# A change to a kernel

A Trainium2 kernel in raw Bass. Each change is traced through the code before it is run; then its result is given, and at the end why.

## The inputs

From the reference program:

~~~python
D_MODEL = 1024
BATCH = 1
SEQ = 128
DEPTH = 1
DEC_BATCH = 1
DEC_SEQ = 1024
PAST_LEN = 128
GRID_W = 64
N_DIR = 2
N_DN_HEADS = 8
DN_HEAD_DIM = 128
D_DN = N_DN_HEADS * DN_HEAD_DIM
D_RG = 1024
N_RG_BLOCKS = 8
RG_BLOCK = D_RG // N_RG_BLOCKS
D_MIX = D_DN + D_RG
CONV_W = 4
CONV_PAD_L = 2
CONV_PAD_R = CONV_W - 1 - CONV_PAD_L
CHUNK = 64
RG_C = 8.0
EPS = 1e-6
OFF_Z = 3 * D_DN
OFF_B = 4 * D_DN
OFF_A = OFF_B + N_DIR * N_DN_HEADS
OFF_RX = OFF_A + N_DIR * N_DN_HEADS
OFF_RG = OFF_RX + D_RG
D_IN = OFF_RG + D_RG
kernel_name = 'hybrid_deltanet_rglru_diffusion_step'
_drawn_inputs = setup_inputs
def setup_inputs(seed: int = 0) -> dict:
    key = jax.random.key(seed)
    ks = jax.random.split(key, 23)
    f32 = jnp.float32
    nrm = lambda k, shape, s: s * jax.random.normal(k, shape, f32)
    L = DEPTH
    dt = jnp.exp(jax.random.uniform(ks[14], (L, N_DIR, N_DN_HEADS), f32, math.log(1e-3), math.log(1e-1)))
    u = jax.random.uniform(ks[22], (L, N_DIR, D_RG), f32, 0.9, 0.999)
    log_sig = jnp.log(u) / RG_C
    return {
        'x_prompt': nrm(ks[0], (BATCH, SEQ, D_MODEL), 1.0),
        'x_sample': nrm(ks[1], (DEC_BATCH, DEC_SEQ, D_MODEL), 1.0),
        'state_delta': nrm(ks[2], (DEC_BATCH, L, N_DIR, N_DN_HEADS, DN_HEAD_DIM, DN_HEAD_DIM), 0.3),
        'state_rglru': nrm(ks[3], (DEC_BATCH, L, N_DIR, D_RG), 0.5),
        'c': nrm(ks[4], (DEC_BATCH, D_MODEL), 1.0),
        'c_ctx': nrm(ks[5], (D_MODEL,), 1.0),
        'ada_w': nrm(ks[6], (L, D_MODEL, 3 * D_MODEL), D_MODEL ** -0.5),
        'ada_b': nrm(ks[7], (L, 3 * D_MODEL), 0.02),
        'pre_norm_w': 1.0 + nrm(ks[8], (L, D_MODEL), 0.02),
        'post_norm_w': 1.0 + nrm(ks[9], (L, D_MODEL), 0.02),
        'w_in': nrm(ks[10], (L, D_MODEL, D_IN), D_MODEL ** -0.5),
        'w_out': nrm(ks[11], (L, D_MIX, D_MODEL), D_MIX ** -0.5),
        'dn_conv_w': nrm(ks[12], (L, CONV_W, 3 * D_DN), CONV_W ** -0.5),
        'dn_a_log': jnp.log(jax.random.uniform(ks[13], (L, N_DIR, N_DN_HEADS), f32, 1.0, 16.0)),
        'dn_dt_bias': dt + jnp.log(-jnp.expm1(-dt)),
        'dn_norm_w': 1.0 + nrm(ks[15], (L, DN_HEAD_DIM), 0.02),
        'rg_conv_w': nrm(ks[16], (L, CONV_W, D_RG), CONV_W ** -0.5),
        'rg_conv_b': nrm(ks[17], (L, D_RG), 0.01),
        'rg_w_r': nrm(ks[18], (L, N_DIR, N_RG_BLOCKS, RG_BLOCK, RG_BLOCK), RG_BLOCK ** -0.5),
        'rg_b_r': nrm(ks[19], (L, N_DIR, D_RG), 0.01),
        'rg_w_i': nrm(ks[20], (L, N_DIR, N_RG_BLOCKS, RG_BLOCK, RG_BLOCK), RG_BLOCK ** -0.5),
        'rg_b_i': nrm(ks[21], (L, N_DIR, D_RG), 0.01),
        'rg_lam': log_sig - jnp.log(-jnp.expm1(log_sig)),
    }
def setup_inputs(seed=0):
    import zlib
    import numpy as np
    out = dict(_drawn_inputs(seed))
    spreads = {}
    factors = {'state_delta': 4.599,
     'state_rglru': 5.957,
     'post_norm_w': 15.892,
     'dn_norm_w': 27.297,
     'rg_conv_b': 3.656,
     'rg_b_r': 44.057,
     'rg_b_i': 8.0}
    for name, (base, spread) in spreads.items():
        noise = np.random.default_rng([zlib.crc32(name.encode()), seed]).standard_normal(out[name].shape)
        drawn = base * np.exp(spread * noise) if base else spread * noise
        out[name] = __import__('jax').numpy.asarray(drawn.astype(out[name].dtype))
    for name, factor in factors.items():
        out[name] = (out[name] * factor).astype(out[name].dtype)
    return out
~~~

## The kernel

This version passes the check below. Parts that the changes do not touch are left out, as marked.

~~~python
import math
from contextlib import ExitStack
import numpy as np
import concourse.bass as bass
from concourse import mybir
ALU = mybir.AluOpType
ACT = mybir.ActivationFunctionType
AX = mybir.AxisListType
F32 = mybir.dt.float32
F32R = mybir.dt.float32r
P = 128
D = 1024
# ... lines 13 to 39 left out
        self.sem, self.before, self.per_head = sem, before, per_head
    def at(self, head, n):
        return head * self.per_head + (self.before + n)
# ... lines 43 to 61 left out
def hybrid_layer(nc, x_prompt, x_sample, state_delta, state_rglru, c, c_ctx, ada_w, ada_b, pre_norm_w,
# ... lines 63 to 66 left out
    with ctx:
# ... lines 68 to 94 left out
        at, off = {}, 0
# ... lines 96 to 211 left out
        w_loaded = [Count(sem("w_loaded0"), 4, 3), Count(sem("w_loaded1"), 5, 3)]
        w_hi_made = Count(sem("w_hi_made"), 9, 6)
        w_lo_made = Count(sem("w_lo_made"), 9, 6)
# ... lines 215 to 316 left out
        def _(sp):
# ... lines 318 to 334 left out
            def load_w(slot, src):
                sp.dma_start(w_raw[:, slot], src).then_inc(w_loaded[slot].sem, 16)
# ... lines 337 to 545 left out
        def _(pe):
# ... lines 547 to 592 left out
            def split_product(out, first, last, slot, k, cols):
                pe.matmul(out, w_hi[:, slot, k], hT_hi[:, k, cols], start=first, stop=False)
                pe.matmul(out, w_hi[:, slot, k], hT_lo[:, k, cols], start=False, stop=False)
                return pe.matmul(out, w_lo[:, slot, k], hT_hi[:, k, cols], start=False, stop=last)
# ... lines 597 to 610 left out
            def project_first(tile):
                pe.wait_ge(w_lo_made.sem, tile + 2)
# ... lines 613 to 619 left out
            def project(first, count, b):
                for u in range(first, first + count):
                    j, g, k = u // 24, u % 24 // 8, u % 8
                    n = u // 8
                    if u % 24 == 0:
                        pe.wait_ge(w_lo_made.sem, w_lo_made.at(b, j + 1))
                    if k == 0:
                        if n == 0:
                            pe.wait_ge(proj_taken.sem, proj_taken.prev(b, 18))
                        elif n == 1:
                            pe.wait_ge(gate_tanh.sem, gate_tanh.at(b, 12))
                        elif n == 14:
                            pe.wait_ge(gate_tanh.sem, gate_tanh.next(b, 3))
                        elif n >= 15:
                            pe.wait_ge(proj_taken.sem, proj_taken.at(b, n))
                        else:
                            pe.wait_ge(proj_taken.sem, proj_taken.at(b, n - 1))
                    o, w = GROUPS[g]
                    mm = split_product(proj_bank(n)[:, 0:w], k == 0, k == KT - 1, j % 2, k, slice(o, o + w))
                    if k == KT - 1:
                        mm.then_inc(projected.sem, 1)
            pe.wait_ge(w_lo_made.sem, 1)
            project_ba(0)
            pe.wait_ge(w_lo_made.sem, 2)
# ... lines 644 to 691 left out
            def phase_a(b, first=False):
# ... lines 693 to 699 left out
                project(48 if first else IN_SCAN, 3, b)
# ... lines 701 to 703 left out
                for f, bank in enumerate(SCORE_BANKS):
# ... lines 705 to 710 left out
                    mm.then_inc(scored.sem, 1)
                    if f == 2:
                        project(51 if first else IN_SCAN + 3, 5, b)
                if first:
                    project(56, 32, b)
                else:
                    project(IN_SCAN + 8, 80 - IN_SCAN, b)
                pe.wait_ge(silued.sem, silued.at(b, 5))
                pe.wait_ge(scores_taken.sem, scores_taken.next(b, 28))
                pe.wait_ge(turn_taken.sem, turn_taken.next(b, 12))
                turn(v_conv, (2, 3, 4))
                if not first:
                    turn_o(b)
                project(88, 24, b)
                pe.wait_ge(wg_in.sem, wg_in.next(b, 4) * 16)
                pe.wait_ge(conv_done.sem, conv_done.at(b, 3))
                for i in range(3):
                    gate(i, b)
                pe.wait_ge(turn_taken.sem, turn_taken.next(b, 21))
                turn(qT, (2, 3, 4))
                project(112, 8, b)
            def q32(d, b, first_unit, units):
                pe.wait_ge(unblocked.sem, unblocked.at(b, d + 1))
                project(first_unit, units, b - 1)
                for c in range(NCH):
                    for n in range(2):
                        k, r = 2 * n + d, 2 * n + 1 - d
                        mm = pe.matmul(banks[Q32_BANKS[d][n]][blk(r), BLK * c:BLK * c + BLK], nmat[blk(k), NCH * d + c, blk(r)],
                                       diagonals(d)[1][blk(k), NCH * d + c, :], start=True, stop=True)
                        if c == NCH - 1:
                            mm.then_inc(Q_done.sem, 1)
            def join32(d, b, first_unit, units):
                pe.wait_ge(Q_taken.sem, Q_taken.at(b, 2 * d + 2))
                project(first_unit, units, b - 1)
                for c in range(NCH):
                    for n in range(2):
                        k, r = 2 * n + d, 2 * n + 1 - d
                        bank, diagonal = banks[JOIN32_BANKS[d][n]], diagonals(d)[0][blk(r), NCH * d + c, :]
                        mm = pe.matmul(bank[blk(k), BLK * c:BLK * c + BLK], Q32[blk(r), c, :], diagonal, start=True, stop=True)
                        if n == d:
                            mm = pe.matmul(bank[blk(r), BLK * c:BLK * c + BLK], diagonal, Q32[blk(r), c, :], start=True, stop=True)
                        if c == NCH - 1:
                            mm.then_inc(dZ_done.sem, 1)
            def q64(d, b, first_unit, units):
                own, other = HALVES[d], HALVES[1 - d]
                pe.wait_ge(dZ_taken.sem, dZ_taken.at(b, 3 * d + 3))
                pe.wait_ge(Zt_placed.sem, Zt_placed.at(b, 2 * d + 2))
                project(first_unit, units, b - 1)
                for bank, (first, n) in zip(Q64_BANKS[d], PARTS):
                    for i in range(n):
                        m = NCH * d + first + i
                        mm = pe.matmul(banks[bank][other, 64 * i:64 * i + 64], nmat[own, m, other], Zt[own, m, own],
                                       start=True, stop=True)
                    mm.then_inc(Q_done.sem, 1)
            def join64(d, b, first_unit, units):
                own, other = HALVES[d], HALVES[1 - d]
                pe.wait_ge(Z_placed.sem, Z_placed.at(b, 4 * d + 4))
                pe.wait_ge(Q_taken.sem, Q_taken.at(b, 6 + 2 * d))
                project(first_unit, units, b - 1)
                for p, (bank, (first, n)) in enumerate(zip(JOIN64_BANKS[d], PARTS)):
                    for i in range(n):
                        mm = pe.matmul(banks[bank][own, 64 * i:64 * i + 64], Q64[other, first + i, :],
                                       Z[other, NCH * d + first + i, other], start=True, stop=True)
                    mm.then_inc(dZ_done.sem, 1)
            def later_gate(i, b):
                d, of_input, (o, n) = i // 6, i % 6 // 3, GROUPS[i % 3]
                pe.wait_ge(gate_tanh.sem, gate_tanh.at(b, i - 1 if i == 3 else i))
                pe.matmul(gate_bank(i)[:, 0:n], wg[:, 2 * of_input + d], xf[:, o:o + n], start=True, stop=True)\
                  .then_inc(gated.sem, 1)
# ... lines 780 to 802 stand in the diff
                def fill(count):
                    if not last:
                        project(cursor[0], count, b)
                    cursor[0] += count
                def gate_product(k, half):
                    mm = pe.matmul(banks[half][0:2, :], silu_c_late[:, :, k], adaw_gate[:, k, 512 * half:512 * half + 512],
                                   start=(k == 0), stop=(k == KT - 1))
                    if k == KT - 1:
                        mm.then_inc(gate_done, 1)
                pe.wait_ge(dZ_taken.sem, dZ_taken.at(b, 10))
                if last:
                    pe.wait_ge(gate_in, 16 * 4)
                for step in range(NCH):
                    chunk = (step, step if step == 0 else NCH - step)
                    if step:
                        for d in range(DIRS):
                            if step == 1:
                                pe.wait_ge(S_in.sem, S_in.at(b, 2) * 16)
                            else:
                                pe.wait_ge(S_made.sem, S_made.at(b, 2 * step - 2 + d + 1))
                            pe.matmul(banks[2 + d][:, 0:P], kT[:, col(chunk[d]):col(chunk[d]) + P], S[:, d],
                                      start=True, stop=True).then_inc(KS_done.sem, 1)
                        for d in range(DIRS):
                            pe.wait_ge(o_made.sem, o_made.at(b, 1 if step == 1 else 2 * step - 2 + d))
                            pe.matmul(banks[6 + d][:, 0:P], qT[:, col(chunk[d]):col(chunk[d]) + P], S[:, d],
                                      start=True, stop=True).then_inc(qS_done.sem, 1)
                        fill(1)
                        if last and step == 1:
                            pe.wait_ge(proj_taken.sem, proj_taken.prev(b, 18))
                        if last:
                            gate_product(step - 1, 0)
                    for d in range(DIRS):
                        if step:
                            pe.wait_ge(rhs_made.sem, rhs_made.at(b, 2 * step - 2 + d + 1))
                        rhs = rhs_v[:, d] if step else vtok[:, 0]
                        pe.matmul(banks[2 + d][:, P:2 * P], Z[:, d * NCH + chunk[d]], rhs, start=True, stop=True)\
                          .then_inc(solved.sem, 1)
                    fill(1)
                    if step < 2:
                        later_gate(10 + step, b)
                    if last and step == 1:
                        pe.wait_ge(gate_tanh.sem, gate_tanh.at(b, 12))
                    if last and step:
                        gate_product(step - 1, 1)
                    if step < NCH - 1:
                        for d in range(DIRS):
                            pe.wait_ge(vnew_made.sem, vnew_made.at(b, 4 * step + d + 1))
                            if step == 1 and d == 0:
                                pe.wait_ge(S_made.sem, S_made.at(b, 2))
                            pe.matmul(banks[4 + d][:, 0:P], ktok[:, chunk[d]], vd[:, d], start=True, stop=True)\
                              .then_inc(S_done.sem, 1)
                    fill(SCAN_FILLS[step] - (2 if step else 1))
                    for d in range(DIRS):
                        pe.wait_ge(vnew_made.sem, vnew_made.at(b, 4 * step + (2 if step < NCH - 1 else 0) + d + 1))
                        if step:
                            pe.wait_ge(qS_taken.sem, qS_taken.at(b, 2 * step - 2 + d + 1))
                        pe.matmul(banks[6 + d if step else 6][:, P:2 * P], decay[:, d * NCH + chunk[d]], vt[:, d],
                                  start=(step > 0 or d == 0), stop=(step > 0 or d == 1)).then_inc(stepped.sem, 1)
            phase_a(-1, first=True)
            for h in range(HEADS - 1):
                joins(h)
                scan(h)
                phase_a(h)
            joins(HEADS - 1, last=True)
            scan(HEADS - 1, last=True)
            turn_o(HEADS - 1)
            pe.wait_ge(oz_made.sem, oz_made.at(HEADS - 1, 4))
            pe.wait_ge(rg_scanned.sem, rg_scanned.at(HEADS - 1, 6))
            pe.transpose(banks[7][0:16, 0:P], hc[:, 244:260], ident).then_inc(states_turned, 1)
# ... lines 872 to 894 left out
        def _(act):
# ... lines 896 to 915 left out
            def high_w(slot, loaded):
                act.wait_ge(w_loaded[slot].sem, loaded)
                act.activation(w_hi[:, slot], w_raw[:, slot], ACT.Copy).then_inc(w_hi_made.sem, 1)
            high_w(1, 16)
# ... lines 920 to 938 left out
            for g in range(len(GROUPS)):
# ... lines 940 to 943 left out
                if g == 0:
                    high_w(0, 16)
# ... lines 946 to 951 left out
            def take_projection(n, b):
                j, g = n // 3, n % 3
                o, w = GROUPS[g]
                act.wait_ge(projected.sem, projected.at(b, n + 1))
                if j < 4:
                    if g == 0:
                        act.wait_ge(conv_done.sem, conv_done.at(b, j + 1))
                    act.activation(raw[:, j % 2, 2 + o:2 + o + w], proj_bank(n)[:, 0:w], ACT.Copy).then_inc(proj_taken.sem, 1)
                else:
                    if g == 0 and j == 4:
                        act.wait_ge(oz_made.sem, oz_made.at(b, 4))
                    elif g == 0:
                        act.wait_ge(rg_out_made.sem, rg_out_made.at(b, 2))
                    act.activation((sz, sg)[j - 4][:, o:o + w], proj_bank(n)[:, 0:w], ACT.Copy).then_inc(proj_taken.sem, 1)
# ... lines 966 to 968 left out
            high_w(1, 32)
# ... lines 970 to 976 left out
            high_w(0, 32)
# ... lines 978 to 985 left out
            high_w(1, 48)
# ... lines 987 to 991 left out
            high_w(0, 48)
# ... lines 993 to 1000 left out
                d, of_input, (o, n) = i // 6, i % 6 // 3, GROUPS[i % 3]
                to, bias = (RC, bi_h) if of_input else (late_rate if d else RA, br_h)
                act.wait_ge(gated.sem, gated.at(b, i + 1))
                act.activation(to[:, o:o + n], gate_bank(i)[:, 0:n], ACT.Tanh, scale=0.5, bias=bias[:, d:d + 1])\
                   .then_inc(gate_tanh.sem, 1)
            def gain_root(d, b):
                act.wait_ge(rg_u_made.sem, rg_u_made.at(b, d + 1))
                act.activation(RB, RB, ACT.Sqrt, scale=0.25).then_inc(rg_root.sem, 1)
            def exp_decay(m, b):
                if m == 0:
                    act.wait_ge(head_cols_made.sem, head_cols_made.next(b, 1))
                if m % NCH == 0:
                    act.wait_ge(masked.sem, masked.next(b, m // NCH + 1))
                act.activation(Zt[:, m], Zt[:, m], ACT.Exp, bias=hcv["ncum"][:, m // NCH, m % NCH:m % NCH + 1])\
                   .then_inc(decay_exped.sem, 1)
            def phase_a(b, first=False):
                for n in range(3):
                    act.wait_ge(turned.sem, turned.next(b, n + 1))
                    ps = banks[2 + n]
                    act.activation(ktok[:, 3 * n:3 * n + 3], ps[:, 0:3 * P].rearrange("p (c d) -> p c d", d=P),
                                   ACT.Copy).then_inc(turn_taken.sem, 1)
                    for i in range(3):
                        c1 = 3 * n + i
                        act.activation(k_squares[:, P * c1:P * c1 + P], ps[:, P * i:P * i + P], ACT.Square,
                                       accum_out=hcc["ssk"][:, c1:c1 + 1]).then_inc(turn_taken.sem, 1)
                if first:
                    for m in range(INST):
                        exp_decay(m, b)
                else:
                    take_projection(4, b)
                    act.wait_ge(o_made.sem, o_made.at(b, 17))
                    act.wait_ge(rg_out_made.sem, rg_out_made.at(b, 1))
                    square_o(b)
                act.wait_ge(ss_done.sem, ss_done.next(b, 1))
                act.activation(hcc["rkinv"], hcc["ssk"], ACT.Sqrt).then_inc(rk_root.sem, 1)
                if not first:
                    take_projection(5, b)
                act.wait_ge(proj_taken.sem, proj_taken.at(b, 6))
                act.wait_ge(rg_out_made.sem, rg_out_made.at(b, 1))
                act.activation(v_conv, raw[:, 1, 0:TW], ACT.Copy, scale=convw[:, 0, bd(b + 17, 1)]).then_inc(v_begun.sem, 1)
                take_projection(6, b)
                act.wait_ge(scores_taken.sem, scores_taken.next(b, 28))
                for q in range(4):
                    act.activation(block_in[blk(q), 0:NCH, :], nmat[blk(q), 0:NCH, blk(q)], ACT.Copy).then_inc(block_copied.sem, 1)
                if not first:
                    act.wait_ge(o_meaned.sem, o_meaned.at(b, 1))
                    act.activation(hcc["rstd"], hcc["rstd"], ACT.Sqrt).then_inc(o_rooted.sem, 1)
                high_w(1, (w_loaded[1].at(b, 2) if not first else 4) * 16)
                take_projection(7, b)
                act.wait_ge(conv_done.sem, conv_done.at(b, 4))
                act.activation(v_conv, v_conv, ACT.Silu, scale=2.0).then_inc(silued.sem, 1)
                take_projection(8, b)
                high_w(0, w_loaded[0].at(b, 3) * 16)
                for n in (9, 10):
                    take_projection(n, b)
                act.wait_ge(rk_root.sem, rk_root.next(b, 1))
                for n in range(3):
                    act.wait_ge(turned.sem, turned.next(b, 3 + n + 1))
                    for i in range(3):
                        c1 = 3 * n + i
                        act.activation(vtok[:, c1], banks[2 + n][:, P * i:P * i + P], ACT.Copy,
                                       scale=hcc["rkinv"][:, c1:c1 + 1]).then_inc(turn_taken.sem, 1)
                take_projection(11, b)
                high_w(1, w_loaded[1].at(b, 3) * 16)
                for n in (12, 13):
                    take_projection(n, b)
                act.wait_ge(head_cols_made.sem, head_cols_made.next(b, 4))
                if not first:
                    act.wait_ge(o_turned.sem, o_turned.at(b, 3))
# ... lines 1070 to 1075 stand in the diff
                    act.wait_ge(turned.sem, turned.next(b, 6 + n + 1))
                    for i in range(3):
# ... lines 1078 to 1084 stand in the diff
                act.activation(RC, RA, ACT.Square).then_inc(rg_t_made.sem, 1)
            def joins(b, last=False):
                def place_Zt(d):
                    act.wait_ge(unblocked.sem, unblocked.at(b, d + 1))
                    m = head_part(d)
                    for q in (2 * d, 2 * d + 1):
                        act.activation(Zt[blk(q), m, blk(q)], diagonals(d)[1][blk(q), m, :], ACT.Copy).then_inc(Zt_placed.sem, 1)
                def take_join32(d):
                    m = head_part(d)
                    for n in range(2):
                        k, r, bank = 2 * n + d, 2 * n + 1 - d, banks[JOIN32_BANKS[d][n]]
                        act.wait_ge(dZ_done.sem, dZ_done.at(b, 2 * d + n + 1))
                        act.activation(Z[blk(k), m, blk(r)], bank[blk(k), 0:NCH * BLK].rearrange("p (c i) -> p c i", i=BLK),
                                       ACT.Copy).then_inc(dZ_taken.sem, 1)
                        if n == d:
                            act.activation(Zt[blk(r), m, blk(k)], bank[blk(r), 0:NCH * BLK].rearrange("p (c i) -> p c i", i=BLK),
                                           ACT.Copy).then_inc(dZ_taken.sem, 1)
                def take_join64(d):
                    own, other = HALVES[d], HALVES[1 - d]
                    for p, (bank, (first, n)) in enumerate(zip(JOIN64_BANKS[d], PARTS)):
                        act.wait_ge(dZ_done.sem, dZ_done.at(b, 5 + 2 * d + p))
                        act.activation(Z[own, head_part(d, first, n), other],
                                       banks[bank][own, 0:64 * n].rearrange("p (c i) -> p c i", i=64), ACT.Copy).then_inc(dZ_taken.sem, 1)
                act.wait_ge(Zt_cleared.sem, Zt_cleared.at(b, 1))
                place_Zt(0)
                place_Zt(1)
# ... lines 1111 to 1137 stand in the diff
                for step in range(NCH):
                    chunk = (step, step if step == 0 else NCH - step)
                    for to, scale in ((vd, "Pdec"), (vt, "Pk")):
                        if to is vd and step == NCH - 1:
                            continue
                        for d in range(DIRS):
                            act.wait_ge(solved.sem, solved.at(b, 2 * step + d + 1))
                            c1 = slice(chunk[d], chunk[d] + 1)
                            act.activation(to[:, d], banks[2 + d][:, P:2 * P], ACT.Copy, scale=hcv[scale][:, d, c1])\
                               .then_inc(vnew_made.sem, 1)
                    if step == 0:
                        act.wait_ge(rg_u_made.sem, rg_u_made.at(b, 2))
                        take_gate(9, b)
                        take_gate(10, b)
                    if step == 1:
                        take_gate(11, b)
                    if not last:
                        for m in range(DECAYS_TO[step], DECAYS_TO[step + 1]):
                            exp_decay(m, b)
                    if step == 2 and not last:
                        high_w(1, w_loaded[1].at(b, 1) * 16)
                    if step == 4:
                        gain_root(1, b)
                    done[1] += SCAN_FILLS[step]
                    while 8 * (done[0] + 1) <= done[1]:
                        if not last and done[0] < 4:
                            take_projection(done[0], b)
                        done[0] += 1
                    if step in (5, 6):
                        x = (sz, sg)[step - 5]
                        act.activation(x, x, ACT.Silu).then_inc(silued.sem, 1)
                if not last:
                    act.wait_ge(conv_done.sem, conv_done.at(b, 1))
                    act.wait_ge(KS_done.sem, KS_done.at(b, 16))
                    act.activation(kT, k_conv, ACT.Silu, scale=2.0).then_inc(silued.sem, 1)
                    high_w(0, w_loaded[0].at(b, 2) * 16)
                    act.wait_ge(conv_done.sem, conv_done.at(b, 2))
                    act.wait_ge(qS_done.sem, qS_done.at(b, 16))
                    act.activation(qT, q_conv, ACT.Silu, scale=2.0).then_inc(silued.sem, 1)
                else:
                    act.wait_ge(o_made.sem, o_made.at(b, 17))
                    act.wait_ge(rg_out_made.sem, rg_out_made.at(b, 1))
                    square_o(b)
            def first_gate(i, b):
                o, n = GROUPS[i]
                act.wait_ge(gated.sem, gated.next(b, i + 1))
                act.activation(RA[:, o:o + n], banks[i % 2][:, 0:n], ACT.Tanh, scale=0.5, bias=br_h[:, 0:1])\
                   .then_inc(gate_tanh.sem, 1)
            def first_decay(b):
                act.wait_ge(gate_tanh.sem, gate_tanh.next(b, 3))
                act.activation(RB, RA, ACT.Tanh, scale=nc8_h[:, 0:1], bias=nc8_h[:, 0:1]).then_inc(rg_t_made.sem, 1)
                act.wait_ge(rg_t_made.sem, rg_t_made.next(b, 1))
                act.activation(RA, RA, ACT.Exp, scale=c8_h[:, 0:1], bias=c8_h[:, 0:1]).then_inc(rg_t_made.sem, 1)
            phase_a(-1, first=True)
            with act.Fori(0, HEADS - 1) as h:
                joins(h)
                scan(h)
                phase_a(h)
            joins(HEADS - 1, last=True)
            scan(HEADS - 1, last=True)
            act.wait_ge(o_meaned.sem, o_meaned.at(HEADS - 1, 1))
            act.activation(hcc["rstd"], hcc["rstd"], ACT.Sqrt).then_inc(o_rooted.sem, 1)
            def high_part(buf, n, loaded):
                act.wait_ge(ot_in[buf], loaded)
                if not isinstance(n, int) or n >= 2:
                    act.wait_ge(y_done, n - 1)
                act.activation(ot_hi[:, buf], ot[:, buf], ACT.Copy).then_inc(ot_hi_made, 1)
            def y_tile(buf, n):
                act.wait_ge(y_done, n + 1)
# ... lines 1207 to 1232 left out
        def _(dve):
# ... lines 1234 to 1269 left out
            def low_w(slot, made):
                dve.wait_ge(w_hi_made.sem, made)
                dve.tensor_tensor(w_lo[:, slot], w_raw[:, slot], w_hi[:, slot].bitcast(F32), ALU.subtract)\
                   .then_inc(w_lo_made.sem, 1)
            low_w(1, 1)
# ... lines 1275 to 1298 left out
            for g in range(len(GROUPS)):
# ... lines 1300 to 1305 left out
                if g == 0:
                    low_w(0, 2)
# ... lines 1308 to 1318 left out
            low_w(1, 3)
# ... lines 1320 to 1355 left out
            low_w(0, 4)
# ... lines 1357 to 1371 left out
            low_w(1, 5)
# ... lines 1373 to 1376 left out
            low_w(0, 6)
# ... lines 1378 to 1427 left out
            def phase_a(b, first=False):
                if not first:
                    conv(2, xf, b + 1, 2)
                    low_w(0, w_lo_made.at(b, 3))
# ... lines 1432 to 1449 left out
                            dve.wait_ge(decay_exped.sem, decay_exped.next(b, m + 1))
                            dve.scalar_tensor_tensor(nmat[:, m], ps[:, i, 0], neg_Pk[:, d, 2 * f + i:2 * f + i + 1],
                                                     Zt[:, m], ALU.mult, ALU.mult).then_inc(scores_taken.sem, 1)
                    for d in range(DIRS):
                        dve.tensor_tensor(dview[:, d, cs], ps[:, :, 1], Zt_rows[:, d, cs], ALU.mult).then_inc(scores_taken.sem, 1)
                dve.wait_ge(scores_taken.sem, scores_taken.next(b, 28))
                for q in range(4):
                    r = slice(BLK * q, BLK * q + BLK)
                    own.later(dve.transpose(block_in[r, NCH:INST, :], nmat[r, NCH:INST, r]))
                if not first:
                    mean_o(b)
                dve.wait_ge(v_begun.sem, v_begun.next(b, 1))
                for t in range(1, 4):
                    conv(3, v_conv, b + 1, t)
                low_w(1, w_lo_made.at(b, 4))
                if not first:
                    norm_o(b)
                dve.wait_ge(block_copied.sem, block_copied.next(b, 4))
                own.settle()
                own(dve.transpose(sub[1].rearrange("p (c r) -> p c r", c=BLK), sub[0].rearrange("p (m c) -> p c m", c=BLK)))
                own(dve.memset(sub[1][:, 0:SQ:BLK + 1], 1.0))
                for k in range(1, BLK - 1):
                    if k == 4:
                        low_w(0, w_lo_made.at(b, 5))
                    if k == 10 and not first:
                        rg_piece("gate", 0, b)
                    if k == 17:
                        low_w(1, w_lo_made.at(b, 6))
                    if k == 14 and not first:
                        gate_o(b)
                    rows = BLK - 1 - k
                    tmp = view("sub_tmp", 0, rows * k).rearrange("p (a b) -> p a b", b=k)
                    own(dve.scalar_tensor_tensor(tmp, X[:, k + 1:, k:k + 1].to_broadcast([P, rows, k]), 1.0,
                                                 X[:, k:k + 1, 0:k].to_broadcast([P, rows, k]), ALU.mult, ALU.mult))
                    own(dve.scalar_tensor_tensor(X[:, k + 1:, 0:k], X[:, k + 1:, 0:k], 1.0, tmp, ALU.mult, ALU.add))
                if not first:
                    dve.wait_ge(prompt_S_stored.sem, prompt_S_stored.at(b, 1) * 16)
                dve.transpose(sub[0].rearrange("p (m b) -> p b m", b=BLK), X.rearrange("p a b -> p b a"))\
                   .then_inc(unblocked.sem, 1)
                dve.transpose(sub[2].rearrange("p (m a) -> p a m", a=BLK), X).then_inc(unblocked.sem, 1)
            def joins(b, last=False):
                def place_Z(d):
                    m = head_part(d)
                    for q in range(4):
                        dve.tensor_copy(Z[blk(q), m, blk(q)], diagonals(d)[0][blk(q), m, :]).then_inc(Z_placed.sem, 1)
                def take_q32(d):
                    for n in range(2):
                        r = 2 * n + 1 - d
                        dve.wait_ge(Q_done.sem, Q_done.at(b, 2 * d + n + 1))
                        dve.tensor_copy(Q32[blk(r), :, :], banks[Q32_BANKS[d][n]][blk(r), 0:NCH * BLK].rearrange("p (c i) -> p c i", i=BLK))\
                           .then_inc(Q_taken.sem, 1)
                def take_q64(d):
                    other = HALVES[1 - d]
                    for p, (bank, (first, n)) in enumerate(zip(Q64_BANKS[d], PARTS)):
                        dve.wait_ge(Q_done.sem, Q_done.at(b, 5 + 2 * d + p))
                        dve.tensor_copy(Q64[other, first:first + n, :],
                                        banks[bank][other, 0:64 * n].rearrange("p (c i) -> p c i", i=64)).then_inc(Q_taken.sem, 1)
                dve.wait_ge(unblocked.sem, unblocked.at(b, 2))
                rg_piece("u", 0, b)
                take_q32(0)
                take_q32(1)
                place_Z(0)
                place_Z(1)
                take_q64(0)
                rg_piece("ix", 0, b)
                take_q64(1)
                rg_piece("bx", 0, b)
                rg_piece("scan", 0, b)
# ... lines 1518 to 1529 stand in the diff
            def scan(b, last=False):
                def background(step):
                    if step == 2:
                        rg_piece("ix", 1, b)
                    if step == 5:
                        rg_piece("bx", 1, b)
                    if step == 6:
                        rg_piece("scan", 1, b)
                        dve.wait_ge(rg_scanned.sem, rg_scanned.at(b, 6))
                    if step == 7:
                        rg_piece("sum", 0, b)
                    if not last:
                        if step == 3:
                            low_w(1, w_lo_made.at(b, 2))
                        for j, t in TAPS[step]:
                            if t == 0 and j == 1:
                                dve.wait_ge(proj_taken.sem, proj_taken.prev(b, 12))
                            elif t == 0:
                                dve.wait_ge(proj_taken.sem, proj_taken.at(b, 3))
                            conv(j, (k_conv, q_conv, xf)[j], b + 1, t)
                    if step == NCH - 1 and last:
                        rg_piece("gate", 0, b)
                dve.wait_ge(head_cols_made.sem, head_cols_made.at(b, 4))
                for step in range(NCH):
                    chunk = (step, step if step == 0 else NCH - step)
                    if step:
                        for d in range(DIRS):
                            dve.wait_ge(KS_done.sem, KS_done.at(b, 2 * step - 2 + d + 1))
                            c1 = slice(chunk[d], chunk[d] + 1)
                            dve.scalar_tensor_tensor(rhs_v[:, d], banks[2 + d][:, 0:P], hcv["negeG"][:, d, c1],
                                                     vtok[:, chunk[d]], ALU.mult, ALU.add).then_inc(rhs_made.sem, 1)
                        for d in range(DIRS):
                            ch, c1 = chunk[d], slice(chunk[d], chunk[d] + 1)
                            dve.wait_ge(qS_done.sem, qS_done.at(b, 2 * step - 2 + d + 1))
                            if step <= 4:
                                dve.tensor_scalar(o_tok[:, ch], banks[6 + d][:, 0:P], hcv["negeG"][:, d, c1], None,
                                                  ALU.mult).then_inc(qS_taken.sem, 1)
                            else:
                                if d == 0:
                                    dve.wait_ge(o_made.sem, o_made.at(b, 2 * step - 1))
                                dve.scalar_tensor_tensor(o_tok[:, ch], banks[6 + d][:, 0:P], hcv["negeG"][:, d, c1],
                                                         o_tok[:, ch], ALU.mult, ALU.add).then_inc(qS_taken.sem, 1)
                    if step < NCH - 1:
                        background(step)
                    if step == 0:
                        for d in range(DIRS):
                            dve.wait_ge(S_done.sem, S_done.at(b, d + 1))
                            dve.tensor_copy(S_new[:, d], banks[4 + d][:, 0:P]).then_inc(S_made.sem, 1)
                        dve.wait_ge(stepped.sem, stepped.at(b, 2))
                        dve.tensor_scalar(o_tok[:, 0], banks[6][:, P:2 * P], -1.0, None, ALU.mult).then_inc(o_made.sem, 1)
                        continue
                    if step < NCH - 1:
                        for d in range(DIRS):
                            dve.wait_ge(S_done.sem, S_done.at(b, 2 * step + d + 1))
                            if step == 1:
                                dve.wait_ge(S_in.sem, S_in.at(b, 2) * 16)
                            else:
                                dve.wait_ge(S_made.sem, S_made.at(b, 2 * step - 2 + d + 1))
                            ch = chunk[d]
                            dve.scalar_tensor_tensor(S[:, d], S[:, d], hcv["gl"][:, d, ch:ch + 1], banks[4 + d][:, 0:P],
                                                     ALU.mult, ALU.add).then_inc(S_made.sem, 1)
                    for d in range(DIRS):
                        ch = chunk[d]
                        dve.wait_ge(stepped.sem, stepped.at(b, 2 * step + d + 1))
                        if d == 0:
                            dve.wait_ge(qS_taken.sem, qS_taken.at(b, 2 * step))
                        dve.tensor_tensor(o_tok[:, ch], o_tok[:, ch], banks[6 + d][:, P:2 * P], ALU.subtract)\
                           .then_inc(o_made.sem, 1)
# ... lines 1598 to 1606 left out
            joins(HEADS - 1, last=True)
            scan(HEADS - 1, last=True)
# ... lines 1609 to 1693 left out
~~~

## The check

Each version is built for the chip and then run in the instruction-level simulator with its race detector on. The run must end, and the outputs must be finite and agree with the reference within bounds. A version can fail by a data race, a semaphore race, a deadlock, NaN or inf, wrong values, a read of memory that it has not written, or a refusal by the build. The simulator fills memory that was never written with NaN and refuses most reads of bytes that still belong to an earlier tile.

## Change 1, to the kernel above

~~~diff
--- before.py
+++ after.py
@@ -780,23 +780,23 @@
             def joins(b, last=False):
                 pe.wait_ge(turn_taken.sem, turn_taken.at(b, 30))
                 pe.wait_ge(oz_made.sem, oz_made.prev(b, 4))
-                q32(0, b, 120, 2)
-                q32(1, b, 122, 1)
+                project(120, 4, b - 1)
+                q32(0, b, 124, 1)
+                q32(1, b, 125, 1)
                 later_gate(3, b)
-                join32(0, b, 123, 2)
-                join32(1, b, 125, 1)
+                join32(0, b, 126, 2)
+                join32(1, b, 128, 1)
                 later_gate(4, b)
-                project(126, 2, b - 1)
+                project(129, 2, b - 1)
                 later_gate(5, b)
-                q64(0, b, 128, 2)
+                q64(0, b, 131, 2)
                 later_gate(6, b)
-                q64(1, b, 130, 1)
-                join64(0, b, 131, 2)
+                q64(1, b, 133, 1)
+                join64(0, b, 134, 2)
                 later_gate(7, b)
-                join64(1, b, 133, 1)
+                join64(1, b, 136, 1)
                 later_gate(8, b)
-                project(134, 6, b - 1)
-                project(140, 4, b - 1)
+                project(137, 7, b - 1)
                 later_gate(9, b)
             def scan(b, last=False):
                 cursor = [0]
@@ -1070,6 +1070,7 @@
                 for i in range(3):
                     first_gate(i, b)
                 first_decay(b)
+                take_projection(14, b)
                 if not first:
                     act.wait_ge(rg_stored.sem, rg_stored.at(b, 2) * 16)
                 for n in range(3):
@@ -1078,7 +1079,6 @@
                         c1 = 3 * n + i
                         act.activation(q_squares[:, P * c1:P * c1 + P], banks[2 + n][:, P * i:P * i + P], ACT.Square,
                                        accum_out=hcc["ssq"][:, c1:c1 + 1]).then_inc(turn_taken.sem, 1)
-                take_projection(14, b)
                 if not first:
                     act.wait_ge(oz_stored.sem, oz_stored.at(b, 1) * 16)
                 act.wait_ge(rg_t_made.sem, rg_t_made.next(b, 2))
@@ -1111,27 +1111,27 @@
                 gain_root(0, b)
                 take_gate(3, b)
                 take_join32(0)
+                take_projection(15, b - 1)
+                take_join32(1)
                 take_gate(4, b)
-                take_join32(1)
-                take_projection(15, b - 1)
                 take_gate(5, b)
                 act.wait_ge(Z_placed.sem, Z_placed.at(b, 8))
                 take_gate(6, b)
+                take_projection(16, b - 1)
                 take_gate(7, b)
                 take_join64(0)
                 take_gate(8, b)
                 take_join64(1)
-                if not last:
-                    high_w(0, w_loaded[0].at(b, 1) * 16)
-                take_projection(16, b - 1)
                 act.wait_ge(rg_scanned.sem, rg_scanned.at(b, 2))
                 act.wait_ge(gate_tanh.sem, gate_tanh.at(b, 9))
                 act.activation(RB, late_rate, ACT.Tanh, scale=nc8_h[:, 1:2], bias=nc8_h[:, 1:2]).then_inc(rg_t_made.sem, 1)
-                take_projection(17, b - 1)
                 act.wait_ge(rg_t_made.sem, rg_t_made.at(b, 4))
                 act.activation(late_rate, late_rate, ACT.Exp, scale=c8_h[:, 1:2], bias=c8_h[:, 1:2]).then_inc(rg_t_made.sem, 1)
                 act.wait_ge(rg_t_made.sem, rg_t_made.at(b, 5))
                 act.activation(RC, late_rate, ACT.Square).then_inc(rg_t_made.sem, 1)
+                if not last:
+                    high_w(0, w_loaded[0].at(b, 1) * 16)
+                take_projection(17, b - 1)
             DECAYS_TO = (0, 4, 9, 12, 18, 18, 18, 18, 18, 18)
             def scan(b, last=False):
                 done = [0, 0]
@@ -1518,12 +1518,12 @@
                 dve.wait_ge(turn_taken.sem, turn_taken.at(b, 30))
                 dve.tensor_scalar(hcc["epsq"], hcc["ssq"], P * EPS, P * EPS * EPS, ALU.mult, ALU.add).then_inc(ss_done.sem, 1)
                 if not last:
-                    low_w(0, w_lo_made.at(b, 1))
                     dve.wait_ge(proj_taken.sem, proj_taken.prev(b, 9))
                     conv(0, k_conv, b + 1, 0)
                     conv(0, k_conv, b + 1, 1)
                 rg_piece("u", 1, b)
                 if not last:
+                    low_w(0, w_lo_made.at(b, 1))
                     conv(0, k_conv, b + 1, 2)
                     conv(0, k_conv, b + 1, 3)
             TAPS = [[], [(1, 0)], [(1, 1)], [(1, 2)], [(1, 3)], [], [], [(2, 0)], [(2, 1)]]
~~~

### Trace

1. Hunks in diff order.
- PE `joins`: `project(120, 4, b - 1)` now stands ahead of `q32(0)`. All later unit numbers shift, and the tail becomes `project(137, 7, b - 1)`. Touched: `proj_bank(15..17)`, `projected`, waits on `proj_taken`.
- ACT `phase_a`: `take_projection(14, b)` moves from after the `q_squares` loop to after `first_decay(b)`. Touched: `sz`, `proj_taken`.
- ACT `joins`: `take_projection(15)` follows `take_join32(0)`, then `take_join32(1)`, then `take_gate(4)`. `take_projection(16)` moves between gates 6 and 7. `high_w(0)` and `take_projection(17)` move to the end. Touched: `sg`, `w_hi` slot 0, `dZ_taken`, `gate_tanh`.
- DVE `joins`: `low_w(0)` moves from before the first two k taps to after `rg_piece("u", 1, b)`. Touched: `w_lo` slot 0, `k_conv`.

2. Is every unit projected once? The calls give 120-123, 124, 125, 126-127, 128, 129-130, 131-132, 133, 134-135, 136, 137-143. That is 24 units, 120 to 143, without gap or repeat. With `n = u // 8`, bank 15 completes at 127, inside `join32(0)`. Bank 16 starts at 128 in `join32(1)` and completes at 135 in `join64(0)`. Bank 17 starts at 136 in `join64(1)` and completes at 143.

3. Can the moved take 14 hang? It waits `projected.at(b, 15)`. PE issues `turn(qT, (2, 3, 4))` and then `project(112, 8, b)`, whose k = 0 wait is `gate_tanh.next(b, 3)`. ACT has done the three `first_gate` calls by then. `turn(qT...)` stands behind `turn_taken.next(b, 21)`: 12 from k and 9 from v, both earlier on ACT. The body of `turn` is left out, but its nine transposes go to three banks, three each, so nothing printed makes it need a `q_squares` take midway. `first_decay` waits only on ACT's own `rg_t_made` and gates. The `sz` write has its guard at take 12 (`oz_made.at(b, 4)`), still ahead. The `rg_stored` wait still precedes the `q_squares` writes. This place closes.

4. Trace of PE against ACT in `joins(b)`, first trip b = 0 with projection index -1.
- `project(120, 4)` needs `proj_taken.at(-1, 15)`, which is take 14, and `w_lo_made.at(-1, 6)`, made in DVE's `phase_a` at k = 17. Both precede `joins`.
- `q32(0)` and `q32(1)` need `unblocked` 1 and 2; units 124 and 125 have no k = 0.
- `later_gate(3)` waits `gate_tanh` 2. `join32(0)` waits `Q_taken` 2 and finishes n = 15.
- ACT: gate 3, `take_join32(0)` on `dZ_done` 1 and 2, then take 15 on `projected` 16. All have been issued by PE.
- `join32(1)`: unit 128 waits `proj_taken` 16, which is take 15. ACT reaches that before `take_join32(1)`, so there is no cycle. Had take 15 stayed behind `take_join32(1)`, this would have closed a circle; the diff moves it ahead.
- `later_gate(4)` waits `gate_tanh` 4 (gate 3 taken). ACT takes join 1, then gate 4. `later_gate(5)` waits 5.

5. Second half of the same trip.
- `q64(0)` waits `dZ_taken` 3, `later_gate(6)` waits `gate_tanh` 6, and `q64(1)` waits `dZ_taken` 6.
- ACT after gate 5 waits `Z_placed` 8. DVE gives this after both `take_q32`, so it needs nothing later from ACT. ACT then takes gate 6.
- Take 16 needs `projected` 17. PE issues 134 and 135 in `join64(0)` after `Z_placed` 4 and `Q_taken` 6. DVE's `take_q64(0)` needs only `Q_done` 5 and 6.
- `later_gate(7)` waits `gate_tanh` 7 (gate 6 taken), which ACT did before take 16.
- `join64(1)` unit 136 waits `proj_taken` 17, which is take 16, and `Q_taken` 8. DVE passes `rg_piece("ix", 0, b)` first; its body is left out, but input gates 3 to 5 are taken by then.
- ACT: gate 7, join64(0), gate 8 (PE: `later_gate(8)` after `join64(1)`, waiting 8), join64(1). `later_gate(9)` waits 9, gate 8 taken.
- ACT's take 17 needs 143, issued before `later_gate(9)`. No cycle on this or a middle head; the last head differs only by skipping `high_w`/`low_w`.

6. Did the old `proj_taken` waits guard PSUM banks that now stand open? Formerly unit 128 stood in `q64(0)` and waited for take 15, which followed `take_join32(1)`; that ordered `q64(0)` after the read of the join32(1) banks. Now `later_gate(5)` waits `gate_tanh` 5, given by `take_gate(4)`, which follows `take_join32(1)`. PE passes it before `q64(0)`, so that guard survives under another name. For q32, `turn_taken.at(b, 30)` already covers the reads of banks 2-4. Scan waits `dZ_taken` 10 itself.

7. Do projections now collide with join outputs? `proj_bank` and the bank tables are left out. For n >= 15 the wait is for take n - 1, the pattern of one reused bank. `first_gate` reads `banks[i % 2]`, and `later_gate(3)` waits only for gate 1, which points to gates on one bank and projections 14-17 on the other. n = 15 ran beside q32/join32 before, so the same bank for 16 and 17 adds no new neighbour. The skill page on PSUM makes two engines on one bank × quadrant a collision; each reuse here is behind a take.

8. Weight slot 0: `high_w(0)` overwrites `w_hi` slot 0, last read by j = 4 (units 96-119). ACT has seen `projected` 15 and more by then. `low_w(0)` waits `w_hi_made.at(b, 1)`, so `w_lo` slot 0 is safe too. PE's unit 0 in `scan` waits `w_lo_made`. Does DVE hang? `rg_piece("u", 1, b)` needs ACT's `rg_t_made` chain, which now stands before `high_w` and waits only `rg_scanned.at(b, 2)`, given by the earlier `rg_piece("scan", 0, b)`. No circle.

9. What ordering did `low_w` lend to the k taps? It held them behind ACT's `take_join64(1)`, hence behind PE's joins. Now the first two taps write `k_conv` behind only `turn_taken` 30 and `proj_taken.prev(b, 9)`. If `k_conv` shared bytes with `Q64`, `Z` or a `sub` buffer, PE could still be reading. The layout is left out, so this cannot be settled by address. `k_conv`'s printed reader is the `kT` Silu at the end of the previous scan; `turn_taken` 30 comes from later ACT work, so that hazard is ordered. The `raw` slot is refilled only after `conv_done.at(b, 1)`, and all four taps keep their order.

10. `sg` and take 17: `scan`'s `Silu` on `sg` runs on ACT at step 6, after take 17. Scan's n = 0 waits `proj_taken.prev(b, 18)`, given at the end of ACT's `joins`, before ACT's scan. No hang follows.

11. Forecast: the rearranged handshakes on PE, ACT and DVE close in every trip, and the moved takes match the moved units. The riskiest new access is unit 128 in `join32(1)`, closed by `take_projection(15, b - 1)` ahead of `take_join32(1)`. The leftover doubt is `k_conv` sharing memory with join buffers, which would be a data race. A pass is the likelier result.

Verdict before the run: it passes the check (chance of passing: 77 in 100).

### Result

The version passed the check. It also gave the right result on a Trainium2 chip.

## Why change 1 passed

A near version deadlocked:

~~~text
DeadlockException: Deadlock detected!
simulate(): machine quiescent with 44 timeline(s) still parked — deadlock:
  core 0 I-10206: parked on SemWait { wait: SyncWait { sync_type: semaphore, id: 190, ant_name: Some("rg_t_made"), wait_mode: sem_ge_reg, wait_value: None, wait_reg: Some("DVE_tmp_10203") }, receive_overhead_ns: 7 }
  core 0 I-11310: parked on SemWait { wait: SyncWait { sync_type: semaphore, id: 174, ant_name: Some("projected"), wait_mode: sem_ge_reg, wait_value: None, wait_reg: Some("SP_tmp_154") }, receive_overhead_ns: 0 }
[cut]
~~~

From that version to this one:

~~~diff
--- before.py
+++ after.py
@@ -1118,9 +1118,9 @@
                 act.wait_ge(Z_placed.sem, Z_placed.at(b, 8))
                 take_gate(6, b)
+                take_projection(16, b - 1)
                 take_gate(7, b)
                 take_join64(0)
                 take_gate(8, b)
                 take_join64(1)
-                take_projection(16, b - 1)
                 act.wait_ge(rg_scanned.sem, rg_scanned.at(b, 2))
                 act.wait_ge(gate_tanh.sem, gate_tanh.at(b, 9))
~~~

The change could most easily have broken where a projection unit moves ahead of a join. `project` makes bank n = 17 wait for `proj_taken.at(b, n)`, which is take 16. Unit 136 now stands inside `join64(1, b, 136, 1)`, ahead of its matmuls. ACT must therefore give take 16 before it needs anything PE issues after unit 136.

The moved line `take_projection(16, b - 1)`, between gates 6 and 7, does this. It needs `projected` 17, reached by units 134 and 135 in `join64(0)`, before PE meets unit 136.

In the near version that line followed `take_join64(1)`. By the code, ACT would stop at `take_gate(8, b)`, since `later_gate(8, b)` follows `join64(1)` on PE, while PE waits in `join64(1)` for take 16. Even past that gate, `take_join64(1)` needs matmuls that PE had not issued.

The message is cut and names neither of these waits. It shows a DVE wait on `rg_t_made` and an SP wait on `projected`, likely downstream: ACT makes the later `rg_t_made` increments after take 16, and `projected` stops growing. The one moved line ties the deadlock to this cycle.

The rule comes from the code: each in-order stream must not wait for work that its partner issues only after waiting for something that stands later in that stream.

The trace in hindsight. Step 5 decided it: take 16 stands before `take_gate(7, b)`, and `join64(1)` unit 136 waits for it. Step 4 closed the like cycle for take 15.

Step 5 is false in "differs only by skipping `high_w`/`low_w`": the last head also skips the four `k_conv` taps and the `proj_taken.prev(b, 9)` wait. Step 8 is false in "waits only `rg_scanned.at(b, 2)`": the chain also waits for `gate_tanh.at(b, 9)` and for `rg_t_made` 4 and 5. The ninth `gate_tanh` increment is ACT's own `take_gate(8, b)`, which stands earlier in its stream and is fed by `later_gate(8, b)`, so no cycle follows.

Step 9 says too much in "behind only": in DVE's stream the first two taps also follow `take_q64(1)`, and so its wait for `Q_done` 8.

Steps 3, 6, 7 and 9 rested partly on left-out code: `turn`, the bank tables, `proj_bank` and the layout. The pass under the race detector settles the doubt about `k_conv` for this version in the simulator.

To carry over. When projection units move between the stages of a two-engine handshake, find for each k = 0 unit the take it waits for. Check that the other engine reaches that take without needing anything issued after the unit.
